# A change to a kernel

A Trainium2 kernel in Tile. Each change is traced through the code before it is run; then its result is given, and at the end why.

## The inputs

From the reference program:

~~~python
D_MODEL = 2048
BATCH = 1
SEQ = 2048
DEPTH = 1
N_MIXERS = 4
N_SWA = (DEPTH + 3) // N_MIXERS
N_RWKV = (DEPTH + 2) // N_MIXERS
N_MLSTM = (DEPTH + 1) // N_MIXERS
N_FOX = DEPTH // N_MIXERS
SWA_HEAD_DIM = 64
SWA_HEADS = D_MODEL // SWA_HEAD_DIM
SWA_KV_HEADS = SWA_HEADS // 8
SWA_GROUP = SWA_HEADS // SWA_KV_HEADS
SWA_WIDTH = SWA_HEADS * SWA_HEAD_DIM
SWA_KV_WIDTH = SWA_KV_HEADS * SWA_HEAD_DIM
SWA_IN = 2 * SWA_WIDTH + 2 * SWA_KV_WIDTH
SWA_WINDOW = 128
SWA_BLOCK = 128
REL_BUCKETS = 32
REL_MAX_DIST = 128
RWKV_HEAD_DIM = 64
RWKV_HEADS = D_MODEL // RWKV_HEAD_DIM
RWKV_DECAY_LORA = 96
RWKV_AAA_LORA = 96
RWKV_N_MIX = 6
MLSTM_HEADS = 8
MLSTM_V_DIM = D_MODEL // MLSTM_HEADS
MLSTM_QK_DIM = MLSTM_V_DIM // 2
MLSTM_QK_WIDTH = MLSTM_HEADS * MLSTM_QK_DIM
MLSTM_V_WIDTH = MLSTM_HEADS * MLSTM_V_DIM
MLSTM_IN = 2 * MLSTM_QK_WIDTH + 3 * MLSTM_V_WIDTH + 2 * MLSTM_HEADS
MLSTM_CHUNK = 128
FOX_HEAD_DIM = 64
FOX_HEADS = D_MODEL // FOX_HEAD_DIM
RMS_EPS = 1e-6
~~~

The reference program's inputs, by name, type and shape:

~~~text
x: float32 [1, 2048, 2048]
rel_bias: float32 [32, 32]
swa_norm: float32 [1, 2048]
swa_w_in: float32 [1, 2048, 4608]
swa_q_gain: float32 [1, 64]
swa_k_gain: float32 [1, 64]
swa_sinks: float32 [1, 32]
swa_w_out: float32 [1, 2048, 2048]
rwkv_norm: float32 [0, 2048]
rwkv_mix: float32 [0, 6, 2048]
rwkv_w_in: float32 [0, 4, 2048, 2048]
rwkv_w0: float32 [0, 2048]
rwkv_w_lora1: float32 [0, 2048, 96]
rwkv_w_lora2: float32 [0, 96, 2048]
rwkv_a0: float32 [0, 2048]
rwkv_a_lora1: float32 [0, 2048, 96]
rwkv_a_lora2: float32 [0, 96, 2048]
rwkv_k_k: float32 [0, 2048]
rwkv_k_a: float32 [0, 2048]
rwkv_r_k: float32 [0, 32, 64]
rwkv_gn_w: float32 [0, 2048]
rwkv_gn_b: float32 [0, 2048]
rwkv_w_out: float32 [0, 2048, 2048]
mlstm_norm: float32 [0, 2048]
mlstm_w_in: float32 [0, 2048, 8208]
mlstm_b_i: float32 [0, 8]
mlstm_b_f: float32 [0, 8]
mlstm_h_gain: float32 [0, 8, 256]
mlstm_w_out: float32 [0, 2048, 2048]
fox_norm: float32 [0, 2048]
fox_w_in: float32 [0, 2048, 8224]
fox_b_f: float32 [0, 32]
fox_q_gain: float32 [0, 64]
fox_k_gain: float32 [0, 64]
fox_w_out: float32 [0, 2048, 2048]
~~~

## The kernel

This version passes the check below.

~~~python
import math
from contextlib import ExitStack
import concourse.bass as bass
import concourse.tile as tile
from concourse import bass_utils, mybir
from concourse.masks import make_identity
from concourse._compat import with_exitstack
F32 = mybir.dt.float32
F32R = mybir.dt.float32r
I8 = mybir.dt.int8
AF = mybir.ActivationFunctionType
ALU = mybir.AluOpType
AX = mybir.AxisListType
P = 128
D = 2048
S = 2048
KT = D // P
HALF = 1024
NB = HALF // P
CH = 512
HEADS = 32
DH = 64
EPS = 1e-6
RAW = 4
NEG = -1e30
@with_exitstack
def swa_layer_kernel(ctx: ExitStack, tc: tile.TileContext, xT: bass.AP, x: bass.AP, w_in: bass.AP,
                     w_out: bass.AP, g_norm: bass.AP, q_gain: bass.AP, k_gain: bass.AP,
                     sinks: bass.AP, band: bass.AP, out: bass.AP):
    nc = tc.nc
    PSUM, DRAM = bass.MemoryType.PSUM, bass.MemoryType.DRAM
    const = ctx.enter_context(tc.tile_pool(name="const", bufs=1))
    big = ctx.enter_context(tc.tile_pool(name="big", bufs=2 * KT))
    st = ctx.enter_context(tc.tile_pool(name="st", bufs=2))
    evp = ctx.enter_context(tc.tile_pool(name="evp", bufs=4))
    at = ctx.enter_context(tc.tile_pool(name="at", bufs=2))
    dram = ctx.enter_context(tc.tile_pool(name="dram", bufs=1, space=DRAM))
    ps_acc = ctx.enter_context(tc.tile_pool(name="ps_acc", bufs=2, space=PSUM))
    ps_s = ctx.enter_context(tc.tile_pool(name="ps_s", bufs=1, space=PSUM))
    ps_t = ctx.enter_context(tc.tile_pool(name="ps_t", bufs=1, space=PSUM))
    ps_o = ctx.enter_context(tc.tile_pool(name="ps_o", bufs=1, space=PSUM))
    k_sp = [dram.tile([2, P, S], F32, name=f"k_sp{g}") for g in range(4)]
    v_sp = [dram.tile([S, P], F32, name=f"v_sp{g}") for g in range(4)]
    o_sp = [dram.tile([2, P, KT, P], F32, name=f"o_sp{t}") for t in range(S // P // 2)]
    r_sp = [dram.tile([NB, P], F32, name=f"r_sp{c}") for c in range(2)]
    ident = const.tile([P, P], F32, name="ident")
    make_identity(nc, ident)
    maskU = const.tile([P, P], I8, name="maskU")
    nc.gpsimd.memset(maskU, 1)
    nc.gpsimd.affine_select(out=maskU, in_=maskU, pattern=[[1, P]], compare_op=ALU.is_gt,
                            fill=0.0, base=0, channel_multiplier=-1)
    negt = const.tile([P, 1], F32, name="negt")
    nc.gpsimd.memset(negt, NEG)
    mhalf = const.tile([P, 16], F32, name="mhalf")
    nc.gpsimd.memset(mhalf, -0.5)
    gT = const.tile([P, KT], F32, name="gT")
    nc.sync.dma_start(out=gT, in_=g_norm)
    ones = const.tile([P, 1], F32, name="ones")
    nc.gpsimd.memset(ones, 1.0)
    msum = const.tile([P, NB, 4], F32, name="msum")
    eps_t = const.tile([P, S // P], F32, name="eps_t")
    rstd = const.tile([P, S // P], F32, name="rstd")
    zero = nc.gpsimd.to_reg(0.0)
    def load_big(kind, c, ks=range(KT), cuts=(0, HALF), xsq=None):
        hi, lo = [], []
        for k in ks:
            raw = st.tile([P, HALF], F32, tag="raw", name="raw", bufs=RAW)
            h = big.tile([P, HALF], F32R, tag="big", name="bigh")
            l = big.tile([P, HALF], F32R, tag="big", name="bigl")
            src = xT if kind == "x" else w_out
            for a, b in zip(cuts, cuts[1:]):
                nc.sync.dma_start(out=raw[:, a:b], in_=src[k * P:(k + 1) * P, c * HALF + a:c * HALF + b])
                if xsq:
                    square_sums(k, raw, a, b, xsq)
                if kind == "x":
                    nc.scalar.activation(out=h[:, a:b], in_=raw[:, a:b], func=AF.Copy, scale=gT[:, k:k + 1])
                    nc.vector.scalar_tensor_tensor(out=l[:, a:b], in0=raw[:, a:b], scalar=gT[:, k:k + 1],
                                                   in1=h[:, a:b].bitcast(F32), op0=ALU.mult, op1=ALU.subtract)
                else:
                    nc.scalar.copy(out=h[:, a:b], in_=raw[:, a:b])
                    nc.vector.tensor_tensor(out=l[:, a:b], in0=raw[:, a:b], in1=h[:, a:b].bitcast(F32), op=ALU.subtract)
            hi.append(h)
            lo.append(l)
        return hi, lo
    def load_stat(src, qs=range(2), cuts=(0, HALF)):
        parts = []
        for q in qs:
            raw = st.tile([P, HALF], F32, tag="raw", name="raw", bufs=RAW)
            for a, b in zip(cuts, cuts[1:]):
                nc.sync.dma_start(out=raw[:, a:b].rearrange("p (k c) -> p k c", c=P),
                                  in_=src[:, q * 8 + a // P:q * 8 + b // P, :])
            for n in range(2):
                h = st.tile([P, CH], F32R, tag="wh", name="wh", bufs=3)
                l = st.tile([P, CH], F32R, tag="wl", name="wl", bufs=3)
                for a, b in zip(cuts, cuts[1:]):
                    a, b = max(a - n * CH, 0), min(b - n * CH, CH)
                    if a < b:
                        r = raw[:, n * CH + a:n * CH + b]
                        nc.scalar.copy(out=h[:, a:b], in_=r)
                        nc.vector.tensor_tensor(out=l[:, a:b], in0=r, in1=h[:, a:b].bitcast(F32), op=ALU.subtract)
                parts.append((h, l))
        return parts
    def gemm(stat, res, acc=None, ks=range(KT)):
        if acc is None:
            acc = ps_acc.tile([P, HALF], F32, tag="acc", name="acc")
        for k in ks:
            h, l = stat[k // 4]
            cs = slice((k % 4) * P, (k % 4 + 1) * P)
            for n in range(2):
                nc.tensor.matmul(acc[:, n * CH:(n + 1) * CH], h[:, cs], res[0][k][:, n * CH:(n + 1) * CH],
                                 start=(k == 0), stop=False)
            for n in range(2):
                nc.tensor.matmul(acc[:, n * CH:(n + 1) * CH], h[:, cs], res[1][k][:, n * CH:(n + 1) * CH],
                                 start=False, stop=False)
            for n in range(2):
                nc.tensor.matmul(acc[:, n * CH:(n + 1) * CH], l[:, cs], res[0][k][:, n * CH:(n + 1) * CH],
                                 start=False, stop=(k == KT - 1))
        return acc
    def square_sums(k, raw, a, b, xsq):
        for i in range(a, b, CH):
            cs = slice(i, i + CH)
            if k == 0:
                nc.scalar.activation(out=xsq[i // CH], in_=raw[:, cs], func=AF.Square)
            else:
                sq = evp.tile([P, CH], F32, tag="ev", name="xq")
                nc.scalar.activation(out=sq, in_=raw[:, cs], func=AF.Square)
                nc.gpsimd.tensor_tensor(out=xsq[i // CH], in0=xsq[i // CH], in1=sq, op=ALU.add)
    def block_sums(b):
        for i in range(4):
            xs = evp.tile([P, CH], F32, tag="ev", name="xb")
            nc.sync.dma_start(out=xs, in_=x[b * P:(b + 1) * P, i * CH:(i + 1) * CH])
            nc.scalar.activation(out=xs, in_=xs, func=AF.Square, accum_out=msum[:, b % NB, i:i + 1])
    def stats(c, xsq=None):
        bs = slice(c * NB, (c + 1) * NB)
        ms = at.tile([P, NB], F32, tag="ms", name="ms")
        if xsq:
            ss = ps_t.tile([P, NB], F32, tag="t", name="xss")
            for b in range(NB):
                nc.tensor.matmul(ss[:, b:b + 1], xsq[b // 4][:, b % 4 * P:(b % 4 + 1) * P], ones, start=True, stop=True)
        else:
            ss = at.tile([P, NB], F32, tag="xss", name="xss", bufs=1)
            nc.vector.tensor_reduce(out=ss, in_=msum, op=ALU.add, axis=AX.X)
        nc.vector.tensor_scalar(out=ms, in0=ss, scalar1=1.0 / D, scalar2=EPS, op0=ALU.mult, op1=ALU.add)
        nc.vector.tensor_scalar(out=eps_t[:, bs], in0=ms, scalar1=EPS, scalar2=None, op0=ALU.mult)
        nc.gpsimd.tensor_tensor(out=rstd[:, bs], in0=ms, in1=mhalf[:, 0:NB], op=ALU.pow)
        tp = ps_o.tile([P, CH], F32, tag="o", name="tp")
        nc.tensor.transpose(out=tp[0:NB, 0:P], in_=rstd[:, bs], identity=ident)
        rr = at.tile([P, CH], F32, tag="lg", name="rr")
        nc.vector.tensor_copy(out=rr[0:NB, 0:P], in_=tp[0:NB, 0:P])
        nc.sync.dma_start(out=r_sp[c][:, :], in_=rr[0:NB, 0:P])
    def load_rb(c):
        rb = const.tile([P, HALF], F32, tag="rb", name=f"rb{c}")
        nc.sync.dma_start(out=rb, in_=r_sp[c].rearrange("b p -> (b p)").partition_broadcast(P))
        return rb
    def evac_q(acc, c):
        part = at.tile([P, 32], F32, tag="part", name="part", bufs=1)
        par2 = at.tile([P, 32], F32, tag="par2", name="par2", bufs=1)
        qs = []
        for n in range(2):
            a = acc[:, n * CH:(n + 1) * CH]
            qq = at.tile([P, 2, CH], F32R, tag="qq", name="qq", bufs=3)
            for h in range(2):
                hs, ls = slice(h * DH, (h + 1) * DH), slice((1 - h) * DH, (2 - h) * DH)
                nc.scalar.copy(out=qq[hs, h], in_=a[hs])
                nc.vector.tensor_tensor(out=qq[ls, h], in0=a[hs], in1=qq[hs, h].bitcast(F32), op=ALU.subtract)
            qs.append(qq)
            sq = evp.tile([P, CH], F32, tag="ev", name="sq")
            nc.scalar.activation(out=sq, in_=a, func=AF.Square)
            sqt = evp.tile([P, CH], F32, tag="ev", name="sqt")
            nc.vector.transpose(out=sqt, in_=sq)
            nc.vector.tensor_reduce(out=part[:, n * 16:(n + 1) * 16], in_=sqt.rearrange("p (j f) -> p j f", f=32),
                                    op=ALU.add, axis=AX.X)
        aq = at.tile([P, 2, NB], F32, tag="aq", name="aq", bufs=1)
        for h in range(2):
            r = slice(h * DH, h * DH + 32)
            nc.vector.tensor_copy(out=par2[r], in_=part[h * DH + 32:(h + 1) * DH])
            for j in range(4):
                nc.vector.tensor_tensor(out=aq[j * 32:(j + 1) * 32, h], in0=part[r].rearrange("p (b j) -> p b j", j=4)[:, :, j],
                                        in1=par2[r].rearrange("p (b j) -> p b j", j=4)[:, :, j], op=ALU.add)
        nc.vector.scalar_tensor_tensor(
            out=aq, in0=aq, scalar=1.0 / DH, in1=eps_t[:, c * NB:(c + 1) * NB].unsqueeze(1).broadcast_to([P, 2, NB]),
            op0=ALU.mult, op1=ALU.add)
        rq = at.tile([P, 2, NB], F32, tag="rq", name="rq", bufs=3)
        nc.gpsimd.tensor_tensor(out=rq.rearrange("p h b -> p (h b)"), in0=aq.rearrange("p h b -> p (h b)"),
                                in1=mhalf, op=ALU.pow)
        return qs, rq
    def scratch(acc, n):
        if all(acc is not a for a in accs):
            return acc[:, n * CH:(n + 1) * CH]
        pool, tag = ((ps_t, "t"), (ps_o, "o"))[n]
        return pool.tile([P, CH], F32, tag=tag, name="tr")
    def copy_out(acc):
        cs = [evp.tile([P, CH], F32, tag="ev", name="kv") for _ in range(2)]
        for n in range(2):
            nc.scalar.copy(out=cs[n], in_=acc[:, n * CH:(n + 1) * CH])
        return cs
    def evac_k(acc, c, pair, kcs):
        ts = []
        ak = at.tile([P, NB, 2], F32, tag="ak", name="ak", bufs=1)
        for n, kc in enumerate(kcs):
            t = scratch(acc, n)
            for j in range(4):
                nc.tensor.transpose(out=t[:, j * P:(j + 1) * P], in_=kc[:, j * P:(j + 1) * P], identity=ident)
            sq = evp.tile([P, CH], F32, tag="ev", name="ksq")
            nc.scalar.activation(out=sq, in_=t, func=AF.Square)
            nc.vector.tensor_reduce(out=ak[:, n * 4:(n + 1) * 4].rearrange("p b g -> p (b g)"),
                                    in_=sq.rearrange("p (a d) -> p a d", d=DH), op=ALU.add, axis=AX.X)
            ts.append(t)
        nc.vector.scalar_tensor_tensor(
            out=ak, in0=ak, scalar=1.0 / DH, in1=eps_t[:, c * NB:(c + 1) * NB].unsqueeze(2).broadcast_to([P, NB, 2]),
            op0=ALU.mult, op1=ALU.add)
        rk = at.tile([P, 2 * NB], F32, tag="rk", name="rk", bufs=1)
        nc.gpsimd.tensor_tensor(out=rk, in0=ak.rearrange("p b g -> p (b g)"), in1=mhalf, op=ALU.pow)
        for n, t in enumerate(ts):
            kn = evp.tile([P, CH], F32, tag="ev", name="kn")
            nc.vector.tensor_tensor(out=kn.rearrange("p (a d) -> p a d", d=DH), in0=t.rearrange("p (a d) -> p a d", d=DH),
                                    in1=rk[:, n * 8:(n + 1) * 8].unsqueeze(2).broadcast_to([P, 8, DH]), op=ALU.mult)
            for j in range(4):
                nc.tensor.transpose(out=t[:, j * P:(j + 1) * P], in_=kn[:, j * P:(j + 1) * P], identity=ident)
        for n, t in enumerate(ts):
            kh = evp.tile([P, CH], F32R, tag="ev", name="kh")
            nc.scalar.activation(out=kh, in_=t, func=AF.Copy, scale=gk)
            kl = evp.tile([P, CH], F32R, tag="ev", name="kl")
            nc.vector.scalar_tensor_tensor(out=kl, in0=t, scalar=gk, in1=kh.bitcast(F32), op0=ALU.mult, op1=ALU.subtract)
            cs = slice(c * HALF + n * CH, c * HALF + (n + 1) * CH)
            for g in range(2):
                gs = slice(g * DH, (g + 1) * DH)
                for i, src in enumerate((kh, kl)):
                    for r in range(2):
                        nc.sync.dma_start(out=k_sp[2 * pair + g][i, r * DH:(r + 1) * DH, cs], in_=src[gs].bitcast(F32))
    def evac_v(acc, c, pair, vcs):
        for n, vc in enumerate(vcs):
            t = scratch(acc, n)
            for j in range(4):
                nc.tensor.transpose(out=t[:, j * P:(j + 1) * P], in_=vc[:, j * P:(j + 1) * P], identity=ident)
            for m in range(2):
                vt = evp.tile([P, 2, 2, 2, DH], F32R, tag="ev", name="vhl")
                for j in range(2):
                    b = c * NB + n * 4 + m * 2 + j
                    tj = t[:, (m * 2 + j) * P:(m * 2 + j + 1) * P].rearrange("p (g d) -> p g d", d=DH)
                    nc.scalar.activation(out=vt[:, j, :, 0, :], in_=tj, func=AF.Copy, scale=rstd[:, b:b + 1])
                    nc.vector.scalar_tensor_tensor(out=vt[:, j, :, 1, :], in0=tj, scalar=rstd[:, b:b + 1],
                                                   in1=vt[:, j, :, 0, :].bitcast(F32), op0=ALU.mult, op1=ALU.subtract)
                t0 = c * HALF + n * CH + m * 2 * P
                for g in range(2):
                    nc.sync.dma_start(
                        out=v_sp[2 * pair + g][t0:t0 + 2 * P, :].rearrange("(j p) e -> p j e", p=P),
                        in_=vt[:, :, g].bitcast(F32).rearrange("p j s d -> p j (s d)"))
    def evac_g(acc, rb):
        gs = []
        for n in range(2):
            cs = slice(n * CH, (n + 1) * CH)
            h = evp.tile([P, CH], F32, tag="ev", name="gh")
            nc.vector.scalar_tensor_tensor(out=h, in0=acc[:, cs], scalar=0.5, in1=rb[:, cs], op0=ALU.mult, op1=ALU.mult)
            gt = at.tile([P, CH], F32, tag="gt", name="gt", bufs=3)
            nc.scalar.activation(out=gt, in_=h, func=AF.Tanh)
            nc.vector.scalar_tensor_tensor(out=gt, in0=gt, scalar=1.0, in1=h, op0=ALU.add, op1=ALU.mult)
            gs.append(gt)
        return gs
    def evac_out(acc, t, c):
        xs = st.tile([P, HALF], F32, tag="raw", name="xs", bufs=RAW)
        co = slice(c * HALF, (c + 1) * HALF)
        nc.sync.dma_start(out=xs, in_=x[t * P:(t + 1) * P, co])
        for n in range(2):
            cs = slice(n * CH, (n + 1) * CH)
            nc.vector.tensor_tensor(out=xs[:, cs], in0=acc[:, cs], in1=xs[:, cs], op=ALU.add)
        nc.sync.dma_start(out=out[t * P:(t + 1) * P, co], in_=xs)
    def load_bias(cb):
        bt = at.tile([P, 2, P], F32, tag="bias", name="bias")
        nc.sync.dma_start(out=bt, in_=band[cb])
        return bt
    def load_kv(g, c, n):
        kk = at.tile([P, 2, 5 * P], F32R, tag="kk", name="kk")
        vv = at.tile([P, 5, P], F32R, tag="vv", name="vv")
        j = c * NB + n * 4
        lo = 0 if j else 1
        ts = slice((j - 1 + lo) * P, (j + 4) * P)
        nc.sync.dma_start(out=kk[:, :, lo * P:].bitcast(F32), in_=k_sp[g][:, :, ts].rearrange("i p t -> p i t"))
        nc.sync.dma_start(out=vv[:, lo:].bitcast(F32), in_=v_sp[g][ts, :].rearrange("(b p) e -> p b e", p=P))
        return kk, vv
    def unit(cb, j, qq, rq, gt, kk, vv, bt):
        i0 = j % 4
        hs = slice(2 * cb, 2 * cb + 2)
        first = j == 0
        s = ps_s.tile([P, 2, 2, 2 * P], F32, tag="s", name="s")
        for b in range(2):
            lo = P if first and b == 0 else 0
            for h in range(2):
                for i in range(2):
                    nc.tensor.matmul(s[:, b, h, lo:], qq[:, h, (i0 + b) * P:(i0 + b + 1) * P],
                                     kk[:, i, (i0 + b) * P + lo:(i0 + b + 2) * P], start=(i == 0), stop=(i == 1))
        if first:
            mask = maskU.unsqueeze(1).broadcast_to([P, 2, P])
            nc.vector.copy_predicated(out=s[:, 0, :, P:], mask=mask, data=negt.unsqueeze(2).broadcast_to([P, 2, P]))
            nc.vector.copy_predicated(out=s[:, 1, :, P:], mask=mask, data=s[:, 1, :, 0:P])
        else:
            sf = s.rearrange("p b h k -> p (b h) k")
            nc.vector.copy_predicated(out=sf[:, :, P:], mask=maskU.unsqueeze(1).broadcast_to([P, 4, P]), data=sf[:, :, 0:P])
        lg = at.tile([P, 2, 2, P], F32, tag="lg", name="lg")
        for b in range(2):
            for h in range(2):
                r = rq[:, h, j % NB + b:j % NB + b + 1]
                nc.vector.scalar_tensor_tensor(out=lg[:, b, h], in0=s[:, b, h, P:], scalar=r, in1=bt[:, h, :],
                                               op0=ALU.mult, op1=ALU.add)
        lf = lg.rearrange("p b h k -> p (b h) k")
        mx = at.tile([P, 2, 2], F32, tag="mx", name="mx")
        nc.vector.tensor_reduce(out=mx.rearrange("p b h -> p (b h)"), in_=lf, op=ALU.max, axis=AX.X)
        nm = at.tile([P, 2, 2], F32, tag="nm", name="nm")
        nc.vector.scalar_tensor_tensor(out=nm, in0=mx, scalar=-1.0, in1=nsink[:, hs].unsqueeze(1).broadcast_to([P, 2, 2]),
                                       op0=ALU.mult, op1=ALU.min)
        es = at.tile([P, 2, 2], F32, tag="es", name="es")
        nc.vector.tensor_tensor(out=es, in0=nm, in1=sink[:, hs].unsqueeze(1).broadcast_to([P, 2, 2]), op=ALU.add)
        den = at.tile([P, 2, 2], F32, tag="den", name="den")
        for b in range(2):
            for h in range(2):
                nc.scalar.activation(out=lg[:, b, h], in_=lg[:, b, h], func=AF.Exp, bias=nm[:, b, h:h + 1],
                                     accum_out=den[:, b, h:h + 1])
        nc.scalar.activation(out=es, in_=es, func=AF.Exp)
        nc.vector.tensor_tensor(out=den, in0=den, in1=es, op=ALU.add)
        nc.vector.reciprocal(out=den, in_=den)
        nc.vector.tensor_tensor(out=lf, in0=lf, in1=den.rearrange("p b h -> p (b h)").unsqueeze(2).broadcast_to([P, 4, P]),
                                op=ALU.mult)
        t = ps_t.tile([P, 4, P], F32, tag="t", name="pt")
        for i in range(4):
            nc.tensor.transpose(out=t[:, i, :], in_=lf[:, i, :], identity=ident)
        ph = at.tile([P, 4, P], F32R, tag="ph", name="ph", bufs=1)
        nc.scalar.copy(out=ph, in_=t)
        pl = at.tile([P, 4, P], F32R, tag="pl", name="pl", bufs=1)
        nc.vector.tensor_tensor(out=pl, in0=t, in1=ph.bitcast(F32), op=ALU.subtract)
        cur, prev = [], []
        for n, src in (("php", ph), ("plp", pl)):
            dst = at.tile([P, 4, P], F32R, tag=n, name=n, bufs=1)
            nc.gpsimd.affine_select(out=dst, in_=src.bitcast(F32), pattern=[[0, 4], [-1, P]], compare_op=ALU.is_gt,
                                    fill=zero, base=0, channel_multiplier=1)
            nc.gpsimd.affine_select(out=src, in_=src.bitcast(F32), pattern=[[0, 4], [1, P]], compare_op=ALU.is_ge,
                                    fill=zero, base=0, channel_multiplier=-1)
            prev.append(dst)
            cur.append(src)
        o = ps_o.tile([P, 4, P], F32, tag="o", name="o")
        for b in range(2):
            terms = [] if first and b == 0 else [(vv[:, i0 + b, :], p) for p in prev]
            terms += [(vv[:, i0 + b + 1, :], p) for p in cur]
            for i, (v, p) in enumerate(terms):
                nc.tensor.matmul(o[:, 2 * b:2 * b + 2, :], v, p[:, 2 * b:2 * b + 2, :],
                                 start=(i == 0), stop=(i == len(terms) - 1))
        bot = at.tile([DH, 4, P], F32, tag="bot", name="bot", bufs=1)
        nc.scalar.copy(out=bot, in_=o[DH:P])
        og = at.tile([P, 2, P], F32, tag="og", name="og", bufs=1)
        for h in range(2):
            nc.vector.tensor_tensor(out=og[h * DH:(h + 1) * DH], in0=o[0:DH, h::2, :], in1=bot[:, h::2, :], op=ALU.add)
        nc.vector.tensor_tensor(out=og, in0=og, in1=gt[:, i0 * P:(i0 + 2) * P].rearrange("p (b q) -> p b q", b=2), op=ALU.mult)
        nc.sync.dma_start(out=o_sp[j // 2][:, :, cb, :].rearrange("b p q -> p b q"), in_=og)
    steps = []
    for c in range(2):
        for pair in range(2):
            steps += [("k", c, pair), ("v", c, pair)]
            for i in range(8):
                steps += [("g", c, pair * 8 + i), ("q", c, pair * 8 + i)]
    for c in range(2):
        steps += [("o", c, t) for t in range(S // P)]
    def stat_src(step):
        kind, c, i = step
        if kind == "o":
            return o_sp[i // 2][i % 2]
        return w_in[{"q": 0, "k": 16, "v": 18, "g": 20}[kind] + i]
    units = {}
    for n, (kind, c, i) in enumerate(steps):
        if kind == "q":
            for b in range(0, NB, 2):
                units.setdefault(n + 1 + b // 4, []).append((i, c * NB + b))
    def evacuate(step, acc, copies=None):
        kind, c, i = step
        if kind == "q":
            queries[i, c] = evac_q(acc, c)
        elif kind == "k":
            with tc.high_priority(offset=400):
                evac_k(acc, c, i, copies or copy_out(acc))
        elif kind == "v":
            evac_v(acc, c, i, copies or copy_out(acc))
        elif kind == "g":
            gates[i, c] = evac_g(acc, rb)
        else:
            evac_out(acc, i, c)
    queries, gates, bias, kv = {}, {}, {}, {}
    s0, s1 = stat_src(steps[0]), stat_src(steps[1])
    st0, st1, res = [], [], ([], [])
    accs = [ps_acc.tile([P, HALF], F32, tag="acc", name="acc") for _ in range(2)]
    xsq = [at.tile([P, CH], F32, tag="bias", name="xsq") for _ in range(2)]
    for q in range(2):
        st0 += load_stat(s0, [q], (0, HALF) if q else (0, 2 * P, HALF))
        for k in range(q * 8, q * 8 + 8):
            h, l = load_big("x", 0, [k], (0, HALF) if k else (0, CH, HALF), xsq)
            res[0].extend(h)
            res[1].extend(l)
            if k % 8 == 0:
                st1 += load_stat(s1, [q])
            gemm(st0, res, accs[0], [k])
            gemm(st1, res, accs[1], [k])
    stat = load_stat(stat_src(steps[2]))
    gk = const.tile([P, 1], F32, name="gk")
    gk2 = const.tile([P, 1], F32, name="gk2")
    for h in range(2):
        nc.sync.dma_start(out=gk[h * DH:(h + 1) * DH], in_=q_gain)
        nc.sync.dma_start(out=gk2[h * DH:(h + 1) * DH], in_=k_gain)
    nc.vector.scalar_tensor_tensor(out=gk, in0=gk, scalar=DH ** -0.5, in1=gk2, op0=ALU.mult, op1=ALU.mult)
    sink = const.tile([P, HEADS], F32, name="sink")
    nc.sync.dma_start(out=sink, in_=sinks.partition_broadcast(P))
    nsink = const.tile([P, HEADS], F32, name="nsink")
    nc.vector.tensor_scalar(out=nsink, in0=sink, scalar1=-1.0, scalar2=None, op0=ALU.mult)
    stats(0, xsq)
    rb = load_rb(0)
    copies = [copy_out(a) for a in accs]
    evacuate(steps[0], accs[0], copies[0])
    evacuate(steps[1], accs[1], copies[1])
    for n, step in enumerate(steps):
        if n < 2:
            continue
        nxt = load_stat(stat_src(steps[n + 1])) if n + 1 < len(steps) else None
        if 4 <= n < 4 + NB:
            block_sums(NB + n - 4)
        elif n == 4 + NB:
            stats(1)
        for cb, j in units.get(n, []):
            c, half = j // NB, j % NB // 4
            if (cb, c) not in bias:
                bias[cb, c] = load_bias(cb)
            if (cb // 4, c, half) not in kv:
                kv[cb // 4, c, half] = load_kv(cb // 4, c, half)
            qs, rq = queries[cb, c]
            unit(cb, j, qs[half], rq, gates[cb, c][half], *kv[cb // 4, c, half], bias[cb, c])
        acc = gemm(stat, res)
        if n + 1 < len(steps) and (steps[n + 1][0] == "o", steps[n + 1][1]) != (step[0] == "o", step[1]):
            with tc.high_priority(offset=300):
                res = load_big("w" if steps[n + 1][0] == "o" else "x", steps[n + 1][1])
        evacuate(step, acc)
        if n == 35:
            rb = load_rb(1)
        stat = nxt
def kernel(**inputs):
    import numpy as np
    import concourse.bacc as bacc
    from concourse.bass_utils import run_bass_kernel_spmd as run
    x = np.ascontiguousarray(np.asarray(inputs["x"])[0])
    dist = (np.arange(P)[:, None] - np.arange(P)[None, :]) % P
    far = 16 + (np.log(np.maximum(dist, 1).astype(np.float32) / 16) / math.log(8) * 16).astype(np.int32)
    bucket = np.where(dist < 16, dist, np.minimum(far, 31))
    arrays = {
        "xT": np.ascontiguousarray(x.T),
        "x": x,
        "w_in": np.ascontiguousarray(np.asarray(inputs["swa_w_in"])[0].reshape(KT, P, 36, P).transpose(2, 1, 0, 3)),
        "w_out": np.ascontiguousarray(np.asarray(inputs["swa_w_out"])[0]),
        "g_norm": np.ascontiguousarray(np.asarray(inputs["swa_norm"])[0].reshape(KT, P).T),
        "q_gain": np.ascontiguousarray(np.asarray(inputs["swa_q_gain"])[0].reshape(DH, 1)),
        "k_gain": np.ascontiguousarray(np.asarray(inputs["swa_k_gain"])[0].reshape(DH, 1)),
        "sinks": np.ascontiguousarray(np.asarray(inputs["swa_sinks"])[0]),
        "band": np.ascontiguousarray(np.asarray(inputs["rel_bias"])[bucket].reshape(P, P, 16, 2).transpose(2, 0, 3, 1)),
    }
    nc = bacc.Bacc("TRN2", target_bir_lowering=False, num_devices=1, dynamic_dma_scratch_size=1024)
    args = [nc.dram_tensor(n, a.shape, mybir.dt.from_np(a.dtype), kind="ExternalInput").ap() for n, a in arrays.items()]
    out = nc.dram_tensor("out", (S, D), F32, kind="ExternalOutput").ap()
    with tile.TileContext(nc, schedule_with_timeline_sim=True) as tc:
        swa_layer_kernel(tc, *args, out)
    r = run(nc, [arrays], core_ids=[0])
    return r.results[0]["out"].reshape(1, S, D)
~~~

## The check

Each version is built for the chip and then run in the instruction-level simulator with its race detector on. The run must end, and the outputs must be finite and agree with the reference within bounds. A version can fail by a data race, a semaphore race, a deadlock, NaN or inf, wrong values, a read of memory that it has not written, or a refusal by the build. The simulator fills memory that was never written with NaN and refuses most reads of bytes that still belong to an earlier tile. Tile gives a tile its slot at its first write; tiles of one tag take their slots in the order in which the code first writes them, while other ready work may be reordered; a deadlock over slots is found when the kernel is built.

## Change 1, to the kernel above

~~~diff
--- before.py
+++ after.py
@@ -54,7 +54,7 @@
     mhalf = const.tile([P, 16], F32, name="mhalf")
     nc.gpsimd.memset(mhalf, -0.5)
     gT = const.tile([P, KT], F32, name="gT")
-    nc.sync.dma_start(out=gT, in_=g_norm)
+    nc.scalar.dma_start(out=gT, in_=g_norm)
     ones = const.tile([P, 1], F32, name="ones")
     nc.gpsimd.memset(ones, 1.0)
     msum = const.tile([P, NB, 4], F32, name="msum")
@@ -103,16 +103,16 @@
     def gemm(stat, res, acc=None, ks=range(KT)):
         if acc is None:
             acc = ps_acc.tile([P, HALF], F32, tag="acc", name="acc")
-        for k in ks:
+        for ns, k in [((0, 1), k) for k in ks if k < 12] + [((n,), k) for n in range(2) for k in ks if k >= 12]:
             h, l = stat[k // 4]
             cs = slice((k % 4) * P, (k % 4 + 1) * P)
-            for n in range(2):
+            for n in ns:
                 nc.tensor.matmul(acc[:, n * CH:(n + 1) * CH], h[:, cs], res[0][k][:, n * CH:(n + 1) * CH],
                                  start=(k == 0), stop=False)
-            for n in range(2):
+            for n in ns:
                 nc.tensor.matmul(acc[:, n * CH:(n + 1) * CH], h[:, cs], res[1][k][:, n * CH:(n + 1) * CH],
                                  start=False, stop=False)
-            for n in range(2):
+            for n in ns:
                 nc.tensor.matmul(acc[:, n * CH:(n + 1) * CH], l[:, cs], res[0][k][:, n * CH:(n + 1) * CH],
                                  start=False, stop=(k == KT - 1))
         return acc
@@ -257,14 +257,17 @@
             nc.vector.scalar_tensor_tensor(out=gt, in0=gt, scalar=1.0, in1=h, op0=ALU.add, op1=ALU.mult)
             gs.append(gt)
         return gs
-    def evac_out(acc, t, c):
+    def evac_out(acc, t, c, last):
         xs = st.tile([P, HALF], F32, tag="raw", name="xs", bufs=RAW)
         co = slice(c * HALF, (c + 1) * HALF)
         nc.sync.dma_start(out=xs, in_=x[t * P:(t + 1) * P, co])
         for n in range(2):
             cs = slice(n * CH, (n + 1) * CH)
             nc.vector.tensor_tensor(out=xs[:, cs], in0=acc[:, cs], in1=xs[:, cs], op=ALU.add)
-        nc.sync.dma_start(out=out[t * P:(t + 1) * P, co], in_=xs)
+            if last:
+                nc.sync.dma_start(out=out[t * P:(t + 1) * P, c * HALF + n * CH:c * HALF + (n + 1) * CH], in_=xs[:, cs])
+        if not last:
+            nc.sync.dma_start(out=out[t * P:(t + 1) * P, co], in_=xs)
     def load_bias(cb):
         bt = at.tile([P, 2, P], F32, tag="bias", name="bias")
         nc.sync.dma_start(out=bt, in_=band[cb])
@@ -380,14 +383,14 @@
         elif kind == "g":
             gates[i, c] = evac_g(acc, rb)
         else:
-            evac_out(acc, i, c)
+            evac_out(acc, i, c, step is steps[-1])
     queries, gates, bias, kv = {}, {}, {}, {}
     s0, s1 = stat_src(steps[0]), stat_src(steps[1])
     st0, st1, res = [], [], ([], [])
     accs = [ps_acc.tile([P, HALF], F32, tag="acc", name="acc") for _ in range(2)]
     xsq = [at.tile([P, CH], F32, tag="bias", name="xsq") for _ in range(2)]
     for q in range(2):
-        st0 += load_stat(s0, [q], (0, HALF) if q else (0, 2 * P, HALF))
+        st0 += load_stat(s0, [q], (0, HALF) if q else (0, P, CH, HALF))
         for k in range(q * 8, q * 8 + 8):
             h, l = load_big("x", 0, [k], (0, HALF) if k else (0, CH, HALF), xsq)
             res[0].extend(h)
~~~

### Trace

1. The diff, hunk by hunk.
- Hunk 1: the load of `gT` moves from `nc.sync` to `nc.scalar`; same tile, same source.
- Hunk 2: `gemm` keeps k < 12 interleaved over both halves, then runs k = 12..15 for n = 0 and again for n = 1. It touches the two banks of `acc`, the `start`/`stop` flags and the lifetimes of tags `wh`, `wl` (bufs=3) and `big`.
- Hunk 3: `evac_out` gains `last`; the final store becomes two stores of `CH` columns from `xs` (tag `raw`).
- Hunk 4: `evacuate` passes `step is steps[-1]`.
- Hunk 5: the first `load_stat` takes cuts `(0, P, CH, HALF)` in place of `(0, 2 * P, HALF)`; tags `raw`, `wh`, `wl`.

2. Hunk 1. Is the DMA legal on that queue? The Trainium skill, "DMA: Bandwidth & Descriptors", states that SP and ACT both issue hardware-generated DMAs and that a cast or an accumulate needs GpSimd. `gT` is F32 [128, 16] and the source is `g_norm` as given, the same plain copy as before. The readers are `scale=gT[:, k:k + 1]` on ScalarE and `scalar=gT[:, k:k + 1]` on VectorE. Sharing a queue with the first reader is not completion. The order comes from the dependency on the tile `gT`, for which Tile emits the wait on the DMA. The DMA itself reads only an input and waits on nothing, so it cannot block the ScalarE instructions behind it.

3. Hunk 2 with the full range. The list is `((0,1),0) ... ((0,1),11)`, then `((0,),12) ... ((0,),15)`, then `((1,),12) ... ((1,),15)`. Each half gets every k once with three products: 16 × 3 = 48 matmuls per half, 96 in all, as before.
Does a `start` clear another group's bits? `start=(k == 0)` fires only in the first entry, once for n = 0 and once for n = 1. `acc` is [128, 1024] F32, 4096 bytes per partition; columns 0:512 and 512:1024 are one 2 KiB bank each. The Trainium skill, "PSUM — Partial Sum Buffer", says the first matmul of a group clears bits only in the bank holding its output. So the two groups stay independent.
`stop=(k == KT - 1)` falls on the third product of k = 15, once per half. In bank 0 it is the last write, in bank 1 likewise. The order of summation within each half is k = 0..15 with hh, hl, lh, so the values are the same as before.

4. Hunk 2 with a single k, from the prologue `gemm(st0, res, accs[0], [k])`. For k = 0 the list is `[((0,1),0)]`. For k = 11 it is `[((0,1),11)]`. For k = 12 the first list is empty and the second is `[((0,),12), ((1,),12)]`; k = 15 is the same with both stops. The comprehension's `k` and `n` are local to it, and `ks` is a range or a list, so it can be iterated three times. Both halves are covered.

5. Does the new order lengthen a tile's life into a slot deadlock? `stat[k // 4]` for k = 12..15 is part 3 alone. That part was already read until the last matmul of the `gemm`, and parts 0..2 are released at the same points. The choice of 12 matches the part boundary, so no additional `wh`/`wl` slot is held. `res[.][12..14]` are now read until near the end of the `gemm` instead of slightly earlier. Their successors in tag `big` (32 slots, 32 live tiles) are written by `load_big` for the next chunk. For their slots those writes wait on these matmuls, and the matmuls need part 3 of `stat` and `acc`, neither of which depends on the new `big` tiles. The delay closes no cycle.

6. Bank 0 now finishes 12 matmuls before bank 1. Can an evacuation collide with TensorE? `evac_g` reads `acc[:, cs]` with n = 0 in bank 0 while matmuls may still write bank 1, a different bank. The read of each half depends on all matmuls that wrote that half, and Tile serializes same-bank pairs of two engines. `scratch` returns `acc[:, n * CH:(n + 1) * CH]` for main-loop steps. The transposes into it are traced after the whole `gemm` and read `kc`, which is the `copy_out` of that half, so they follow the copy by data.

7. Hunks 3 and 4. `steps[-1]` is `("o", 1, 15)`. In the main loop `step` comes from `enumerate(steps)`, so it is the same object and `is` holds only at the last trip. The argument is evaluated only in the `else` branch. With t = 15, c = 1: n = 0 stores `xs[:, 0:512]` to `out[1920:2048, 1024:1536]`; n = 1 stores `xs[:, 512:1024]` to `out[1920:2048, 1536:2048]`. The ranges are disjoint, in bounds, and together equal `co`. Each store is traced directly after the `tensor_tensor` that writes its `xs[:, cs]`. The first store reads columns 0:512 while the second add writes 512:1024, so there is no overlap. For a middle trip, such as t = 7, c = 0, `if not last` issues the old store.

8. Hunk 5, the loads. With q = 0 the pairs are (0,128), (128,512), (512,1024). The source slices are `src[:, 0:1, :]`, `src[:, 1:4, :]`, `src[:, 4:8, :]`. The destinations rearranged with c = 128 are [128,1,128], [128,3,128], [128,4,128]; the shapes agree. All eight k-blocks are loaded once.

9. Hunk 5, the splits. The inner loop rebinds `a, b` afresh on each trip.
- n = 0: (0,128) gives `h[:, 0:128]`; (128,512) gives `h[:, 128:512]`; (512,1024) gives a = 512, b = 512 and is skipped.
- n = 1: (0,128) gives a = 0, b = −384, skipped; (128,512) gives a = 0, b = 0, skipped; (512,1024) gives a = 0, b = 512 with `r = raw[:, 512:1024]`.
Is any column of `h` or `l` left unwritten before `gemm` reads `h[:, cs]`? Part 0 is written on 0:128 and 128:512, part 1 on 0:512. k = 0 reads 0:128 of part 0, k = 3 reads 384:512, k = 7 reads 384:512 of part 1. Every read is covered.

10. Slots in the prologue. The count and the first-write order of tiles are unchanged: one `raw`, then `wh`, `wl` for n = 0, then for n = 1. Only the number of writes into them differs, one more DMA. No pool grows.

11. Weighing. No step leads to a failure. The riskiest new access is the early read of bank 0 of `acc` while the k = 12..15 matmuls still write bank 1. It is closed by the slice `acc[:, n * CH:(n + 1) * CH]`, which keeps each half in its own bank with its own `start` and `stop`. The next is the new cut set, closed by `if a < b` with full coverage. A residual risk is a changed schedule exposing a slot deadlock, for which step 5 found no cycle. The version is expected to pass.

Verdict before the run: it passes the check (chance of passing: 91 in 100).

### Result

The version passed the check.

## Why change 1 passed

A near version deadlocked:

~~~text
DeadlockException: Deadlock detected!
Tile wh_22654 (needed by I-22656, InstTensorCopy from kernel.py::99) is waiting for a slot of tag 'wh' (without tag= or offset=, a tile's tag is its name) of pool 'st' (bufs=3); all of that tag's slots are held by wh_22640, wh_22644, wh_22650.
If the tiles on a line above must be live at the same time, raise bufs= for their tag or give some of them another tag.
  line 464, in kernel: with tile.TileContext(nc, schedule_with_timeline_sim=True) as tc:
~~~

From that version to this one:

~~~diff
--- before.py
+++ after.py
@@ -101,8 +101,8 @@
                 parts.append((h, l))
         return parts
-    def gemm(stat, res, acc=None, ks=range(KT), halves=((0, 1),)):
+    def gemm(stat, res, acc=None, ks=range(KT)):
         if acc is None:
             acc = ps_acc.tile([P, HALF], F32, tag="acc", name="acc")
-        for ns, k in ((ns, k) for ns in halves for k in ks):
+        for ns, k in [((0, 1), k) for k in ks if k < 12] + [((n,), k) for n in range(2) for k in ks if k >= 12]:
             h, l = stat[k // 4]
             cs = slice((k % 4) * P, (k % 4 + 1) * P)
@@ -432,5 +432,5 @@
             qs, rq = queries[cb, c]
             unit(cb, j, qs[half], rq, gates[cb, c][half], *kv[cb // 4, c, half], bias[cb, c])
-        acc = gemm(stat, res, halves=((0, 1),) if nxt else ((0,), (1,)))
+        acc = gemm(stat, res)
         if n + 1 < len(steps) and (steps[n + 1][0] == "o", steps[n + 1][1]) != (step[0] == "o", step[1]):
             with tc.high_priority(offset=300):
~~~

The change could most easily have broken at the slots of tag `wh`. A `load_stat` over both q makes four parts, but `tag="wh", name="wh", bufs=3` gives three slots, and `wl` has three as well. Part 3 can be written only after the last reader of an earlier part has run. That rule comes from the code and the message.

The near version ran the last step with `halves=((0,), (1,))`: n = 0 over all k, then n = 1 over all k. Parts 0, 1 and 2 were then still to be read by the n = 1 pass. That pass is traced behind the n = 0 matmuls of k = 12..15, and those need part 3. The two passes write different banks, so that the n = 1 matmuls did not run ahead is inferred from the deadlock. The message fits this: `wh_22654` waits while `wh_22640`, `wh_22644`, `wh_22650` hold all slots. These are likely part 3 and parts 0 to 2 of the last step; the message does not name the step.

This version splits the halves only for `k >= 12`. Since `stat[k // 4]` gives part 3 for k = 12..15, both halves finish part 0 at k = 3, part 1 at k = 7 and part 2 at k = 11, as in the starting kernel. The slot for part 3 is free before its first reader. A run on the chip: not run.

The trace in hindsight. Step 5 decided it: it tied the split at 12 to the boundary of `stat[k // 4]` and found parts 0 to 2 released at the old points, which is what the near version lacked. It did not set four parts against three slots explicitly. No step that bears on the result is found false. Step 10 is loose: only `raw` gets one more write, while `wh` and `wl` get as many as before with the cut moved from 256 to 128. Steps 2 and 6 rested on Tile's dependency tracking, which the printed kernel does not show; the simulator pass agrees with them. The doubt in step 11 about a slot deadlock from a changed schedule is settled for this build.

To carry over. When a change reorders the loops that consume tiles of a tag with fewer `bufs` than tiles per step, find the last reader of each tile in the new order. Check that a slot is released before the first reader of the tile that needs it.
